# A change to a kernel

A Trainium2 kernel in raw Bass. Each change is traced through the code before it is run; then its result is given, and at the end why.

## The inputs

From the reference program:

~~~python
D_MODEL = 1024
BATCH = 1
SEQ = 256
DEPTH = 2
GRID_W = 64
CTX_LEN = 256
HEAD_DIM = 64
N_HEADS_TOTAL = D_MODEL // HEAD_DIM
A_HEADS = N_HEADS_TOTAL // 2
A_KV_HEADS = A_HEADS // 4
A_REP = A_HEADS // A_KV_HEADS
B_HEADS = N_HEADS_TOTAL // 4
C_HEADS = N_HEADS_TOTAL // 4
DIFF_DIM = HEAD_DIM // 2
WIN_H_MAX = 8
WIN_W = 16
Q_BLOCK = 128
FFN_DIM = ((8 * D_MODEL // 3 + 127) // 128) * 128
ROPE_THETA = 10000.0
EPS = 1e-6
IN_SIZES = (A_HEADS * HEAD_DIM, A_KV_HEADS * HEAD_DIM, A_KV_HEADS * HEAD_DIM,
            B_HEADS * HEAD_DIM, B_HEADS * HEAD_DIM, B_HEADS * HEAD_DIM,
            C_HEADS * HEAD_DIM, C_HEADS * HEAD_DIM, C_HEADS * HEAD_DIM)
IN_COLS = A_HEADS * HEAD_DIM + 2 * A_KV_HEADS * HEAD_DIM + 3 * B_HEADS * HEAD_DIM + 3 * C_HEADS * HEAD_DIM
N_META = 16
BLOCK = 128
N_PAD = BLOCK - N_META
FOX_HEADS = 8
FOX_HEAD_DIM = D_MODEL // 16
FOX_WIDTH = FOX_HEADS * FOX_HEAD_DIM
GLA_HEADS = 4
GLA_WIDTH = D_MODEL // 2
GLA_DK = GLA_DV // 2
def setup_inputs(seed=0):
    out = dict(first_inputs(seed))
    for name, value in second_inputs(seed + 1).items():
        if name != "x":
            out[name + "_2"] = value
    return out
def setup_inputs(seed=0):
    import zlib
    import numpy as np
    out = dict(_drawn_inputs(seed))
    spreads = {}
    factors = {'g_norm1': 8.0,
     'gq_a': 8.0,
     'gk_a': 8.0,
     'gq_b': 8.0,
     'gk_b': 8.0,
     'rpb_b': 8.0,
     'gq_c': 8.0,
     'gk_c': 8.0,
     'lambda_q1': 6.446,
     'lambda_k1': 5.477,
     'lambda_q2': 5.983,
     'lambda_k2': 3.208,
     'g_subln': 22.815,
     'g_norm2': 5.505,
     'conv_b': 5.971,
     'g_gla_out_2': 95.966,
     'g_post_ffn1_2': 24.032,
     'g_pre_ffn2_2': 22.549,
     'g_post_ffn2_2': 45.577,
     'w_alpha_up_2': 4.149,
     'b_alpha_2': 8.0,
     'b_f_2': 64.0,
     'g_pre_ffn1_2': 8.0,
     'g_pre_mix_2': 8.0,
     'g_post_mix_2': 26.657}
    for name, (base, spread) in spreads.items():
        noise = np.random.default_rng([zlib.crc32(name.encode()), seed]).standard_normal(out[name].shape)
        drawn = base * np.exp(spread * noise) if base else spread * noise
        out[name] = __import__('jax').numpy.asarray(drawn.astype(out[name].dtype))
    for name, factor in factors.items():
        out[name] = (out[name] * factor).astype(out[name].dtype)
    return out
~~~

## The kernel

This version passes the check below. Parts that the changes do not touch are left out, as marked.

~~~python
import math
from contextlib import ExitStack
import numpy as np
import concourse.bass as bass
from concourse import mybir
F32 = mybir.dt.float32
F32R = mybir.dt.float32r
I32 = mybir.dt.int32
ALU = mybir.AluOpType
ACT = mybir.ActivationFunctionType
AX = mybir.AxisListType
P = 128
# ... lines 13 to 111 left out
def build_program(nc, io):
# ... lines 113 to 115 left out
    with ctx:
# ... lines 117 to 264 left out
        ps = ctx.enter_context(nc.psum_tensor("ps", [P, 8, BANK], F32))
# ... lines 266 to 387 left out
        fox_copied = sem("fox_copied")
        fox_pv = sem("fox_pv")
        fox_h = sem("fox_h")
        fox_l = sem("fox_l")
        gla_h = sem("gla_h")
        gla_l = sem("gla_l")
        merge_y = sem("merge_y")
        merge_h = sem("merge_h")
        merge_l = sem("merge_l")
        def col(name, layer, i=0):
            r = row[name, layer] + i
            return cols[:, bass.ds(r, 1)]
        def late_lo(l):
            return NMETA if l == 1 else 0
        class Norm:
            def __init__(self, key, idx, T, nsq, nh32, nrstd, kind, layer, which):
                self.idx, self.T, self.kind, self.layer, self.which = idx, T, kind, layer, which
                self.nsq, self.nh32, self.nrstd = nsq, nh32, nrstd
                self.lo = late_lo(layer) if key in ("post_mix", "pre_ffn2", "post_ffn2") else 0
                self.rstd = nrstd[:, 1, self.lo:T]
                self.post = None
        norms = {}
        def add_norm(key, *a):
            norms[key] = Norm(key[0], len(norms), *a)
        for l in range(2):
            add_norm(("n1", l), T1, nsq, nh32, nrstd, "mod", l, 0)
            add_norm(("n2", l), T1 if l == 0 else TX, nsq, nh32, nrstd, "mod", l, 1)
        before = None
        for l in range(2):
            for f in ("ffn1", "mix", "ffn2"):
                opening = before is None
                add_norm(("pre_" + f, l), T2, nsq0 if opening else nsq2, nh322, nrstd0 if opening else nrstd2, "gain", l,
                         "g_pre_" + f + "_2")
                n = norms["pre_" + f, l]
                n.post, n.rstd = before, rstd_mix[:] if f == "mix" else n.nrstd[:, 2, n.lo:]
                add_norm(("post_" + f, l), T2, nsq2, nh322, nrstd2, "post", l, {"ffn1": 0, "mix": 1, "ffn2": 2}[f])
                before = norms["post_" + f, l]
        order = sorted(norms.values(), key=lambda n: n.idx)
        split_before, post_before = {}, {}
        a = b = 0
        for n in order:
            split_before[n.idx], post_before[n.idx] = a, b
            if n.kind == "post":
                b += 1
            else:
                a += 1
        def segments(n):
            if n.T == T1:
                return ((0, TX, 0, X0, X0), (TX, TC, 1, 0, 0))
            return ((0, TX, 0, X0, 0),)
        def xs(k, lo):
            return xT[:, k, X2 + lo:T1]
        class PairStep:
            def __init__(self, l, n, idx, qt, m, ends):
# ... lines 442 to 449 stand in the diff
                q0 = qt * P
                self.q, self.k, self.bias, self.v = [], [], [], []
                for c in range(2):
                    r0, n = 64 * c, 64
                    if p < 4:
                        keys, tile = [h[:, 8, :] for h in (qkH, qkL)] if p // 2 == c else [swapH, swapL], p
                        self.v.append(64 * (p // 2))
                    elif p < 6:
                        keys, tile = [h[:, 5 + p, :] for h in (qkH, qkL)], p
                        self.v.append(P + 64 * (2 * (p - 4) + c))
                        if qt < 2:
                            self.bias.append(bias_b[:, qt, 2 * (p - 4) + c, :])
                    else:
                        keys, tile = [h[:, 5 + p, :] for h in (qkH, qkL)], p
                        self.v.append(384 + 64 * (2 * (p - 6) + c))
                        r0, n = r0 + 32 * m, 32
                    self.q.append([h[r0:r0 + n, tile, q0:q0 + P] for h in (qkH, qkL)])
                    self.k.append([h[r0:r0 + n, self.k0:self.k0 + self.nk] for h in keys])
        PAIRS = (6, 7, 0, 1, 2, 3, 4, 5)
        PAIR_STEPS = (40, 20)
        def pair_steps(l):
            out, tiles = [], 4 if l == 0 else 2
            for idx, p in enumerate(PAIRS):
                maps = 2 if p >= 6 else 1
                for qt in range(tiles):
                    for m in range(maps):
                        out.append(PairStep(l, len(out), idx, qt, m, qt == tiles - 1 and m == maps - 1))
            assert len(out) == PAIR_STEPS[l]
            return out
        def meta_done(l):
            return (meta_read, 1) if l == 0 else (cross_ready, 2)
        GATE_PARTS = ((0, 4), (4, 8), (8, 10), (10, 12), (12, 14), (14, 15), (15, 16))
        def gate_of(l, g):
            return gate_sig, len(GATE_PARTS) * l + [g < j1 for _, j1 in GATE_PARTS].index(True) + 1
        ORDER = mix_order()
        GLA_OUT = [i for i, (kind, _) in enumerate(ORDER) if kind == "gla"]
        class FoxStep:
            def __init__(self, l, i):
                self.i, self.g, self.p, self.qt = i, 12 * l + i, i // FOX_PER[l], i % FOX_PER[l] + l
                self.first = i % FOX_PER[l] == 0
                self.q0, self.m = TILES2[self.qt]
                self.nk = self.q0 + self.m
        def fox_step(l, i):
            return FoxStep(l, i) if 0 <= i < 4 * FOX_PER[l] else None
        def head_tiles(l):
            tq = T1 if l == 0 else TX
            return ([(8, 1, 0, 0, T1), (9, 3, 0, None, T1), (10, 3, 0, None, T1), (11, 5, 1, 1, T1), (12, 5, 1, 1, T1)]
                    + [(6, 4, 1, 1, tq), (7, 4, 1, 1, tq)] + [(t, 0, 0, 0, tq) for t in range(4)]
                    + [(4, 2, 0, None, tq), (5, 2, 0, None, tq)])
        N_HEADT = 13
        ropes_before = [0]
        for t in head_tiles(0):
            ropes_before.append(ropes_before[-1] + (t[3] is not None))
        N_ROPE = ropes_before[-1]
# ... lines 504 to 514 left out
        S = stages
# ... lines 516 to 518 left out
        def presplit(st, s, first):
            return isinstance(s.j, int) and st.n0 + s.j < first.n0 + 2
        def after_tile(st, t):
            g = st.g0 + t
            return bank_free[g % 4], g // 4 + 2
# ... lines 524 to 526 left out
        def _(sp):
# ... lines 528 to 536 left out
            for st in stages.values():
                w = io[st.source[0]][st.source[1]]
                first = st.source[2] if len(st.source) > 2 else 0
                down = st.name.startswith("down")
                for s in steps(sp, st.n, 12 if down else RING):
# ... lines 542 to 549 left out
                    else:
                        size = CH
                        src = w[bass.ds(s.j + first, 1)].rearrange("o p c -> (o p) c")
# ... lines 553 to 559 left out
        def _(pool):
# ... lines 561 to 565 left out
            for l in range(2):
# ... lines 567 to 571 left out
                def attention_tables():
                    pool.dma_start(band[:], io["band"]).then_inc(attn_tables, 16)
                    for qt in range(2):
                        for r in range(2):
                            first = 3 - (2 * qt + r)
                            pool.dma_start(bias_b[64 * r:64 * r + 64, qt].rearrange("p h (k c) -> p h k c", c=64),
                                           io["rpb"][l, :, :, first:first + 4, :]).then_inc(attn_tables, 16)
# ... lines 579 to 596 left out
                for st in pair_steps(l):
# ... lines 598 to 644 left out
        def _(pe):
# ... lines 646 to 689 left out
                        out = ps[:, banks[t // 2 if w == 2 else 0], (t % (4 // w)) * w * P:(t % (4 // w) + 1) * w * P]
                        for k in range(KT):
                            b_h, b_l = wh[:, slot:slot + w, k * P:(k + 1) * P], wl[:, slot:slot + w, k * P:(k + 1) * P]
                            last = product(out, hH[:, k, t0:t0 + P], hL[:, k, t0:t0 + P], b_h, b_l, k == 0, k == KT - 1)
                        if t == len(tiles) - 1:
                            last.then_inc(chunk_used, w)
                        hook(i, t)
            def ada_chunk(bank, t, chunk, pad):
                for k in range(KT):
                    j = 32 * (k % 4)
                    last = pe.matmul(ps[j:j + 32, bank, t * P:(t + 1) * P], pad[:, k, :], chunk[:, k * P:(k + 1) * P],
                                     start=k < 4, stop=k >= 4)
                last.then_inc(ada_used, 1)
            def turn_rows(bank, g, rows):
                for t in range(4):
                    last = pe.matmul(ps[:, bank, bass.ds(g * 8 + 2 * t, 2)], rows[:, t * P:(t + 1) * P], ada_sel[:],
                                     start=True, stop=True)
                last.then_inc(ada_turned, 1)
            def widen(s):
                if s.j:
                    return
                pe.wait_ge(c_turn_ready, 1)
                for v in range(2):
                    for j in range(4):
                        last = pe.transpose(ps[:, 4 + 2 * v, j * P:(j + 1) * P], c_turn[:, v, j, :], ident[:])
                    last.then_inc(c_turned, 1)
            def fold_sums():
                pe.wait_ge(fold_ready, 1)
                pe.wait_ge(c_summed, 2 * NADA)
                for g in range(2):
                    last = pe.matmul(ps[64 * g:64 * g + 64, 7, 0:2 * NADA], fold[:], c_sums[:, g, :], start=True, stop=True)
                last.then_inc(ada_turned, 1)
            def down(st, T, src, p0, lo=0):
                for s in steps(pe, st.n, 12):
                    slot, bank, part = (st.n0 + s.k) % RING, (st.g0 + s.k // 3) % 4, s.k % 3
                    pe.wait_ge(l_split, RING + st.n0 + s.j + 1)
                    if part == 0:
                        pe.wait_ge(bank_free[bank], s.i + (st.g0 + s.k // 3) // 4 + 1)
                    for k in range(DOWN_PARTS[part]):
                        kk = 8 * part + k
                        if s.k < 3 and (kk == 0 or kk >= FT - 2):
                            pe.wait_ge(actL_ready, p0 + (FT - 2 if kk == 0 else kk + 1))
                        last = product(ps[:, bank, lo:T], *tile_w(slot, k), src[0][:, kk, lo:T], src[1][:, kk, lo:T],
                                       kk == 0, kk == FT - 1)
                    last.then_inc(chunk_used, 1)
            def norm(n):
                pe.wait_ge(sq_added, (KT - 2) * (n.idx + 1))
                pe.matmul(ps[:, 5, 0:n.T], ones[:], n.nrstd[:, 0, 0:n.T], start=True, stop=False)
                pe.wait_ge(sq_ready, 8 * n.idx + 8)
                pe.matmul(ps[:, 5, 0:n.T], ones[:], n.nsq[:, 1, 0:n.T], start=False, stop=True).then_inc(ss_ready, 1)
            def late_norm(n):
                pe.wait_ge(sum_ready, n.idx - 3)
                pe.matmul(ps[:, 5, n.lo:T2], ones[:], n.nrstd[:, 0, n.lo:], start=True, stop=False)
                pe.wait_ge(sq_ready, 8 * n.idx + 8)
                pe.matmul(ps[:, 5, n.lo:T2], ones[:], n.nsq[:, KT - 1, n.lo:], start=False, stop=True).then_inc(ss_ready, 1)
            def pair_attention(l):
# ... lines 746 to 751 stand in the diff
                            last = pe.matmul(ps[:, b + c, 0:st.nk], st.q[c][qi], st.k[c][ki], start=not (qi or ki), stop=qi == 1)
                    if st.bias:
                        for c in range(2):
                            last = pe.matmul(ps[:, b + c, 0:TX], ident[:], st.bias[c], start=False, stop=True,
                                             skip_group_check=True)
                    last.then_inc(pair_s, 1)
                def turn(st):
                    pe.wait_ge(pair_scaled, st.g + 1)
                    if st.g >= 1:
                        pe.wait_ge(even_copied, st.g)
                        pe.wait_ge(odd_copied, st.g)
                    for c in range(2):
                        for k0 in range(0, st.nk, P):
                            last = pe.transpose(ps[:, 4 + c, k0:k0 + P], probs[:, st.g % 4, c, k0:k0 + P], ident[:])
                    last.then_inc(pair_pt, 1)
                def values(st):
                    pe.wait_ge(even_copied, st.g + 1)
                    pe.wait_ge(odd_copied, st.g + 1)
                    if l == 0 and st.g == 0:
                        pe.wait_ge(mod_ready, 2)
                    if st.first and st.idx in (2, 3):
                        pe.wait_ge(diff_ln, 2 * l + st.idx - 1)
                    if st.first and st.idx >= 4:
                        pe.wait_ge(pair_l, 6 * l + st.idx - 3)
                    for kt in range(st.nk // P):
                        for c in range(2):
                            last = pe.matmul(ps[64 * c:64 * c + 64, st.bank, st.qt * P:(st.qt + 1) * P],
                                             v_tok[:, st.k0 // P + kt, st.v[c]:st.v[c] + 64],
                                             probsT[:, st.g % 2, c, kt * P:(kt + 1) * P],
                                             start=st.opens and kt == 0, stop=st.closes and kt == st.nk // P - 1)
                    last.then_inc(pair_pv, 1)
                run = pair_steps(l)
                n, tq = len(run), T1 if l == 0 else TX
                def early(i):
                    if i == 0:
# ... lines 787 to 792 stand in the diff
                    if i < n and not run[i].early:
                        scores(run[i])
                    if 3 <= i < n + 3:
                        turn(run[i - 3])
                    if 4 <= i < n + 4:
                        values(run[i - 4])
                    if 6 <= i < n + 6 and run[i - 6].last and run[i - 6].diff:
                        st = run[i - 6]
                        pe.wait_ge(diff_sq, 2 * l + st.idx + 1)
                        pe.matmul(ps[:, st.bank, 0:tq], blocks[:, 0, :], rtmp[:, 0].rearrange("p a t -> p (a t)")[:, 0:tq],
                                  start=True, stop=True).then_inc(diff_ms, 1)
            pe.sem_inc(chunk_used, RING)
            pe.wait_ge(rows_loaded, 16)
            pe.wait_ge(tables_loaded, 16)
            pe.wait_ge(consts_set, 1)
            for g in range(n_rows // P):
                last = pe.transpose(ps[:, g // 4, (g % 4) * P:(g % 4 + 1) * P], rows_in[:, g, :], ident[:])
            last.then_inc(cols_psum, 1)
            pe.wait_ge(lam_prod, 1)
            for l in range(2):
                last = pe.matmul(ps[:, 6, 2 * l:2 * l + 2], ones[:], lam[:, l, 0:2], start=True, stop=True)
            last.then_inc(lam_sum, 1)
            for l in range(2):
                tq = T1 if l == 0 else TX
                n = norms["n1", l]
                if l == 1:
                    norm(n)
                else:
                    pe.wait_ge(silu_c_ready, 1)
                    for j in range(ADA_FIRST):
                        g, slot = j // 4, j % ADA_RING
                        if j % 4 == 0 and g >= 2:
                            pe.wait_ge(ada_row_ready, g - 1)
                        pe.wait_ge(ada_loaded[slot], 16 * (j // ADA_RING + 1))
                        ada_chunk(3 + g % 2, j % 4, ada_raw[:, slot, :], silu_first)
                        if j % 4 == 3 and g >= 1:
                            pe.wait_ge(ada_row_ready, g)
                            turn_rows(7 - (g - 1) % 2, g - 1, ada_rows)
                        if j == 2 * 4 - 1:
                            norm(n)
                        if j == 3 * 4 - 1:
                            first_group(S["k0"], hh_ready, h_ready, 0, T=T1, ks=range(0, 2))
                    first_group(S["k0"], hh_ready, h_ready, 0, T=T1, ks=range(2, 4))
                    pe.wait_ge(ada_row_ready, ADA_FIRST // 4)
                    turn_rows(6, ADA_FIRST // 4 - 1, ada_rows)
                    first_group(S["k0"], hh_ready, h_ready, 0, T=T1, ks=range(4, KT))
                def rest_ada(h):
                    if l == 1:
                        return
                    g = (ADA_FIRST + 2 * h) // 4
                    if h % 2 == 0:
                        pe.wait_ge(ada_row_ready, g)
                        if h:
                            turn_rows(7, g - 1, ada_rows)
                    for j in ada_hook(h):
                        pe.wait_ge(ada_rest_loaded[j % 2], 16 * (h + 1))
                        ada_chunk(6, j % 4, ada_rest[:, j % 2, :], silu_first)
                tiles = head_tiles(l)
                def head_sums(i):
                    _, _, size, _, T = tiles[i]
                    if i == 0:
                        pe.wait_ge(head_tables, 32 * (l + 1))
                    pe.wait_ge(head_sq, N_HEADT * l + i + 1)
                    if i > l:
                        pe.wait_ge(head_ln, N_HEADT * l + i - l)
                    pe.matmul(ps[:, sum_bank(l, i), 0:T], blocks[:, size, :], hsq[:, i % 2, 0:T], start=True, stop=True).then_inc(head_ss, 1)
                def rotated(i):
                    if tiles[i][3] is None:
                        return
                    pe.wait_ge(head_n, N_HEADT * l + i + 1)
                    if ropes_before[i]:
                        pe.wait_ge(roped, roped_by(l, i) - 1)
                    pe.matmul(ps[:, 5, 0:TX], blocks[:, 2, :], qk[:, tiles[i][0], 0:TX], start=True, stop=True).then_inc(rot_ready, 1)
                def in_values(i, t):
                    if i == 0 and t == 3:
                        head_sums(N_HEADT - 1)
                        rest_ada(11)
                        rotated(N_HEADT - 2)
                    if i and t % 2:
                        rest_ada(10 + 2 * i + t // 2)
                        if i == 1 and t == 1:
# ... lines 874 to 880 stand in the diff
                rest_ada(0)
                for i in range(GROUP, N_HEADT):
                    st, s, bank, (_, _, _, _, T) = head_chunk(l, i)
                    slot = (st.n0 + s.j) % RING
                    pe.wait_ge(l_split, RING + st.n0 + s.j + 1)
                    pe.wait_ge(bank_free[bank], (st.g0 + s.j) // 4 + 1)
                    for k in range(KT):
                        last = product(ps[:, bank, 0:T], *tile_w(slot, k), hH[:, k, 0:T], hL[:, k, 0:T], k == 0, k == KT - 1)
                    last.then_inc(chunk_used, 1)
                    head_sums(SUMS[i][0])
                    rest_ada(i - 2)
                    for t in SUMS[i][1:]:
                        head_sums(t)
                    for t in TURNS.get(i, ()):
                        rotated(t)
                attention = pair_attention(l)
                early = next(attention)
                token_major(S[f"v{l}"], [t * P for t in range(4)], in_values)
# ... lines 899 to 905 stand in the diff
                pe.wait_ge(bias_ready, l + 1)
                next(attention, None)
                pe.wait_ge(pair_l, 6 * (l + 1))
                pe.wait_ge(diff_l, 2 * (l + 1))
                feature_major(S[f"out{l}"], tq, peel=1 - l, after=None if l else widen)
                n = norms["n2", l]
                norm(n)
                first_group(S[f"up{l}"], hh_ready, h_ready, 8 * split_before[n.idx], T=tq)
                feature_major(S[f"up{l}"], tq, skip=GROUP)
                down(S[f"down{l}"], tq, (actH, actL), pair0[f"up{l}"])
                if l == 0:
                    fold_sums()
            def mix(l):
                st, n = S[f"mix_{l}"], norms["pre_mix", l]
                def dense(ci):
                    kind, di = ORDER[ci]
                    slot = (st.n0 + ci) % RING
                    pe.wait_ge(l_split, RING + st.n0 + ci + 1)
                    if kind != "dense":
                        out_tiles(kind, di, slot)
                        return
                    bank = di if di < 4 else di % 2
                    if di < 4:
                        pe.wait_ge(bank_free[bank], (st.g0 + di) // 4 + 1)
                    else:
                        pe.wait_ge(mix_evicted, MIX_DENSE * l + (di - 1 if di >= 6 else di - 3))
                    lo = late_lo(l) if di >= FIRST_GR else 0
                    for k in range(KT):
                        last = product(ps[:, bank, lo:T2], *tile_w(slot, k), hH[:, k, lo:T2], hL[:, k, lo:T2], k == 0, k == KT - 1)
                        if ci == GROUP and k == 5:
                            late_norm(n)
                    last.then_inc(chunk_used, 1)
                def out_tiles(kind, j, slot):
                    high, low = (foxHL[:, 0:4], foxHL[:, 4:8]) if kind == "fox" else (glaH[:], glaL[:])
                    pe.wait_ge(*((fox_l, 4 * (l + 1)) if kind == "fox" else (gla_l, l + 1)))
                    for o in range(2):
                        t = 2 * j + o + (8 if kind == "gla" else 0)
                        if t >= 4:
                            pe.wait_ge(out_evicted, 16 * l + t - 3)
                        else:
                            pe.wait_ge(*((fox_max, FOX_END[l]) if t < 2 else (fox_copied, FOX_END[l])))
                        for k in range(4):
                            last = product(ps[:, 2 + t % 4, lo:T2], *tile_w(slot, 4 * o + k), high[:, k, lo:], low[:, k, lo:],
                                           k == 0, k == 3)
                        last.then_inc(chunk_used if o else out_psum, 1)
                def scores(u):
                    if u.i:
                        pe.wait_ge(fox_max, u.g)
                    else:
                        pe.wait_ge(vt_copied, 8 * (l + 1))
                        pe.wait_ge(cum_ready, l + 1)
                        pe.wait_ge(mix_set, l + 1)
                    pe.wait_ge(mix_evicted, MIX_DENSE * l + FIRST_FQK + 2 * u.p + 2)
                    for c in range(2):
                        r = slice(64 * c, 64 * c + 64)
# ... lines 961 to 978 left out
                def values(u):
# ... lines 980 to 982 left out
                    elif u.first:
# ... lines 984 to 1046 left out
                for ci in range(GROUP, MIX):
# ... lines 1048 to 1070 left out
                    if u:
                        scores(u)
# ... lines 1073 to 1107 left out
        def _(act):
# ... lines 1109 to 1152 left out
            def exps(st):
                act.wait_ge(pair_max, st.g + 1)
                if st.g >= 4:
                    act.wait_ge(pair_pt, st.g - 3)
                for c in range(2):
                    last = act.activation(probs[:, st.g % 4, c, 0:st.nk], ps[:, st.scores + c, 0:st.nk], ACT.Exp,
                                          bias=hmax[:, st.g % 2, c:c + 1], accum_out=hsum[:, st.g % 4, c:c + 1])
                last.then_inc(pair_exp, 1)
            def pair_attention(l):
# ... lines 1162 to 1179 left out
                run = pair_steps(l)
                n = len(run)
                for i in range(n + 7):
# ... lines 1183 to 1188 left out
                    if i < n and not run[i].early:
                        exps(run[i])
# ... lines 1191 to 1328 left out
                        for c in range(2):
                            w = sp[0:u.m, u.i % 3, c, 0:u.nk]
                            last = act.activation(w, w, ACT.Exp, bias=hmax[0:u.m, u.i % 2, c:c + 1], scale=-1.0,
                                                  accum_out=hsum[0:u.m, u.i % 4, c:c + 1])
                        last.then_inc(fox_exp, 1)
                    p, rest = divmod(ci - FOX_AT - 3 - FOX_PER[l], FOX_PER[l])
                    if 0 <= p < 4 and rest == 0:
                        act.wait_ge(fox_pv, 12 * l + FOX_PER[l] * (p + 1))
                        act.activation(foxHL[:, p, lo:], ps[:, 6, lo:T2], ACT.Copy).then_inc(fox_h, 1)
                    if ci == SILU_AT:
                        act.wait_ge(mix_evicted, MIX_DENSE * l + FIRST_GATE)
                        act.activation(gr[:, :, lo:], gr[:, :, lo:], ACT.Silu).then_inc(gr_silu, 1)
                    if ci == SILU_AT + 2:
                        act.wait_ge(gla_m, l + 1)
                        act.wait_ge(fox_pv, FOX_END[l])
                        act.activation(glaH[:, :, lo:], gsb[:, :, lo:], ACT.Copy).then_inc(gla_h, 1)
                merged(3)
            act.wait_ge(cols_ready, 1)
            link(act.activation(silu_c[:], cols[:, 0:16].rearrange("p (s k) -> p k s", s=2), ACT.Silu))
            act.activation(silu_first[:, :, 0:2], silu_c[:], ACT.Copy).then_inc(silu_c_ready, 1)
            for l in range(2):
                n = norms["n1", l]
                if l == 0:
                    act.preload_act_table_set("natural_log_exp_and_others")
                    act.wait_ge(lam_sum, 1)
                    act.activation(lam[:, :, 2:4], ps[:, 6, 0:4].rearrange("p (l c) -> p l c", c=2), ACT.Exp).then_inc(lam_exp, 1)
                    for k in range(KT):
                        if k % (KT // 2) == 0:
                            act.wait_ge(x_loaded[k // (KT // 2)], 32)
                        square(n, k)
                    for c in range(AHEAD - 1):
                        split(Stage("", None, 0, 0, 0, 0), Step(0, c, RING), 0)
                root(n)
                tq = T1 if l == 0 else TX
                if l == 0:
                    split(Stage("", None, 0, 0, 0, 0), Step(0, AHEAD - 1, RING), 0)
                modulated(n)
                tiles = head_tiles(l)
                def head_root(i):
                    g, T = N_HEADT * l + i, tiles[i][4]
                    act.wait_ge(head_ss, g + 1)
                    if i >= 2:
                        act.wait_ge(head_n, g - 1)
                    act.activation(hln[:, i % 2, 0:T], ps[:, sum_bank(l, i), 0:T], ACT.Ln, bias=eps_col[:]).then_inc(head_ln, 1)
                    act.wait_ge(head_ln, g + 1)
                    act.activation(hrs[:, i % 2, 0:T], hln[:, i % 2, 0:T], ACT.Exp, scale=-0.5).then_inc(head_rs, 1)
                def head_high(i):
                    t, turned, T = tiles[i][0], tiles[i][3], tiles[i][4]
                    act.wait_ge(head_n, N_HEADT * l + i + 1)
                    if turned is not None:
                        act.wait_ge(roped, roped_by(l, i))
                    act.activation(qkH[:, t, 0:T], qk[:, t, 0:T], ACT.Copy).then_inc(qk_high, 1)
                def after_values(i):
                    if i == 0:
# ... lines 1383 to 1391 stand in the diff
                    split(st, s)
                    wait_tile(st, s)
                    if i == 3:
                        head_root(0)
                    if i == 2:
                        act.activation(qk[:, t, 0:T], ps[:, bank, 0:T], ACT.Copy).then_inc(bank_free[bank], 1)
                        continue
                    if i == 3:
                        act.wait_ge(*after_tile(S[f"k{l}"], 2))
                        act.wait_ge(head_ss, N_HEADT * l + 1)
                        act.activation(hsq[:, 0, 0:T], qk[:, tiles[2][0], 0:T], ACT.Square).then_inc(head_sq, 1)
                    if i >= 3:
                        act.wait_ge(head_ss, N_HEADT * l + i - 1)
                    act.activation(hsq[:, i % 2, 0:T], ps[:, bank, 0:T], ACT.Square).then_inc(head_sq, 1)
                    act.activation(qk[:, t, 0:T], ps[:, bank, 0:T], ACT.Copy).then_inc(bank_free[bank], 1)
                    for t in SUMS.get(i, ())[i == 3:]:
                        head_root(t)
                    for t in TURNS.get(i, ()):
                        head_high(t)
                values_to_sbuf(S[f"v{l}"], v_tok, 4, after_values)
                pair_attention(l)
                def sum_products(c, products):
                    for v in range(2):
                        act.wait_ge(c_product, 2 * c + v + 1)
                        for g in range(2):
                            last = act.activation(products[:, v, g, :], products[:, v, g, :], ACT.Copy,
                                                  accum_out=c_sums[:, g, bass.ds(2 * c + v, 1)])
                        last.then_inc(c_summed, 1)
                n = norms["n2", l]
                for s in steps(act, 8, RING, peel=2):
                    split(S[f"out{l}"], s)
                    if s.j:
                        act.wait_ge(*after_tile(S[f"out{l}"], s.j - 1))
                        square(n, s.j - 1)
                    if l == 0 and s.j == 0:
                        for v in range(2):
                            act.wait_ge(c_turned, v + 1)
                            act.activation(c_wide[:, v, :], ps[:, 4 + 2 * v, :], ACT.Copy).then_inc(c_wide_ready, 1)
                    if l == 0 and s.j in (2, 4, 6):
                        sum_products(s.j // 2 - 1, products_a)
                act.wait_ge(*after_tile(S[f"out{l}"], KT - 1))
                square(n, KT - 1)
                root(n)
                modulated(n)
                st = S[f"up{l}"]
                p0 = pair0[f"up{l}"]
                def round_act(back, j):
                    act.wait_ge(act32_ready, p0 + j + 1)
                    act.activation(actH[:, bass.ds(j, 1), 0:tq].rearrange("p a t -> p (a t)"), act32[:, back % 2, 0:tq],
                                   ACT.Copy).then_inc(actH_ready, 1)
                for s in steps(act, st.n, RING, peel=1, tail=2 * (1 - l)):
                    bank, r, part = (st.g0 + s.k) % 4, (s.k // 2) % 2, s.k % 2
                    pair = s.over(0, 2)
                    split(st, s)
# ... lines 1446 to 1464 left out
                for s in steps(act, 24, 12, peel=2):
                    split(st, s)
                    if s.k % 3 == 2:
                        t = s.j // 3
                        act.wait_ge(*after_tile(st, t))
# ... lines 1470 to 1478 left out
            for l in range(2):
# ... lines 1480 to 1499 left out
                def one(buf, first=0):
                    return lambda s: buf[:, bass.ds(s.j + first, 1), lo:].rearrange("p a t -> p (a t)")
# ... lines 1502 to 1522 left out
        def _(dve):
# ... lines 1524 to 1642 left out
            def largest(st):
                dve.wait_ge(pair_s, st.g + 1)
                dve.tensor_reduce(hmax[:, st.g % 2, :], ps[:, st.scores:st.scores + 2, 0:st.nk], AX.X, ALU.max,
                                  negate=True).then_inc(pair_max, 1)
            def pair_attention(l):
                tq = T1 if l == 0 else TX
                crs = rtmp[:, 1].rearrange("p a t -> p (a t)")[:, 0:tq]
                run = pair_steps(l)
                n = len(run)
                for i in range(n + 7):
# ... lines 1653 to 1657 left out
                    if i < n and not run[i].early:
# ... lines 1659 to 1905 left out
            for l in range(2):
# ... lines 1907 to 1956 left out
                        shifted(n, 2 * g)
                        shifted(n, 2 * g + 1)
                        if g < 2:
                            ada_rows_of(g + 2, 3 + g % 2)
                    dve.sem_inc(mod_ready, 1)
                else:
                    norm(norms["n1", 1], before_scale=lambda: modulation(0, NADA, ADA_GROUPS))
                tiles = head_tiles(l)
                def head_scaled(i):
                    t, gcol, _, _, T = tiles[i]
                    dve.wait_ge(head_rs, N_HEADT * l + i + 1)
                    dve.scalar_tensor_tensor(qk[:, t, 0:T], qk[:, t, 0:T], qgain[:, l, gcol:gcol + 1], hrs[:, i % 2, 0:T],
                                             ALU.mult, ALU.mult).then_inc(head_n, 1)
                def head_roped(i):
                    t, which = tiles[i][0], tiles[i][3]
                    if which is None:
                        return
                    b = ropes_before[i] % 2
                    dve.wait_ge(rot_ready, roped_by(l, i))
                    dve.tensor_tensor(rtmp[:, b, 0], qk[:, t, 0:TX], rope[:, 2 * which], ALU.mult)
                    link(dve.tensor_tensor(rtmp[:, b, 1], ps[:, 5, 0:TX], rope[:, 2 * which + 1], ALU.mult))
                    dve.tensor_tensor(qk[:, t, 0:TX], rtmp[:, b, 0], rtmp[:, b, 1], ALU.add).then_inc(roped, 1)
                def head_low(i):
                    t, T = tiles[i][0], tiles[i][4]
                    dve.wait_ge(qk_high, N_HEADT * l + i + 1)
                    dve.tensor_tensor(qkL[:, t, 0:T], qk[:, t, 0:T], qkH[:, t, 0:T].bitcast(F32), ALU.subtract).then_inc(qk_low, 1)
                for i in range(N_HEADT):
                    st, s, _, _ = head_chunk(l, i)
                    if i >= GROUP:
                        rest_rows(i - 3)
                    split(st, s)
                    for t in TURNS.get(i - 1, ()):
                        head_low(t)
                    for t in SUMS.get(i, ())[:1]:
                        head_scaled(t)
                    for t in TURNS.get(i, ()):
                        head_roped(t)
                    for t in SUMS.get(i, ())[1:]:
                        head_scaled(t)
                    if i == N_HEADT - 1:
                        dve.wait_ge(attn_tables, 16 * 5 * (l + 1))
                        for qt in range(2):
                            v = bias_b[:, qt]
                            last = dve.tensor_tensor(v, v, band[:].unsqueeze(1).to_broadcast([P, 4, TX]), ALU.min)
                        last.then_inc(bias_ready, 1)
                st = S[f"v{l}"]
                split(st, Step(0, 0, RING))
                head_low(N_HEADT - 3)
                head_scaled(N_HEADT - 1)
                head_roped(N_HEADT - 2)
                head_low(N_HEADT - 2)
                rest_rows(11)
                split(st, Step(0, 1, RING))
                head_roped(N_HEADT - 1)
# ... lines 2011 to 2017 stand in the diff
                split(st, Step(0, 4, RING))
                if l == 0:
                    modulation(ADA_FIRST, NADA, ADA_GROUPS)
                pair_attention(l)
                if l == 0:
                    for v in range(2):
                        tiles_of = silu_c[:].rearrange("p (s j) c -> p c j s", s=2)[:, v]
                        last = dve.tensor_copy(c_turn[:, v].rearrange("p j (s f) -> p j s f", s=2),
                                               tiles_of.unsqueeze(3).to_broadcast([P, 4, 2, 64]))
                    last.then_inc(c_turn_ready, 1)
                    dve.tensor_reduce(fold[:], ident[:].rearrange("p (s f) -> p f s", s=2), AX.X, ALU.add).then_inc(fold_ready, 1)
                tq = T1 if l == 0 else TX
                def in_out(t):
                    if t >= 2:
                        add_square(norms["n2", l])
                def in_down(t):
                    if t >= 2:
                        add_square(norms["n1", 1])
                add_gated(S[f"out{l}"], l, 16, tq, RING, then=in_out)
                norm(norms["n2", l])
                st = S[f"up{l}"]
                p0 = pair0[f"up{l}"]
                segs = tq // TX
                def rest_act(back, j):
                    dve.wait_ge(actH_ready, p0 + j + 1)
                    one = (slice(None), bass.ds(j, 1), slice(0, tq))
                    dve.tensor_tensor(actL[one].rearrange("p a t -> p (a t)"), act32[:, back % 2, 0:tq],
                                      actH[one].rearrange("p a t -> p (a t)").bitcast(F32), ALU.subtract).then_inc(actL_ready, 1)
                for s in steps(dve, st.n, RING, peel=1):
                    bank, r, part = (st.g0 + s.k) % 4, (s.k // 2) % 2, s.k % 2
                    pair = s.over(0, 2)
                    split(st, s)
                    g = 2 * p0 + s.j
                    dve.wait_ge(conv_mid, g + 1)
                    w0 = row["conv_w", l] + FT * part
                    y = conv[:, r, part, 0:tq].rearrange("p (s t) -> p s t", s=segs)
                    v = ps[:, bank, 0:tq].rearrange("p (s t) -> p s t", s=segs)
                    dve.scalar_tensor_tensor(y[:, :, 1:TX], v[:, :, 0:TX - 1], cols[:, bass.ds(pair + w0, 1)],
                                             y[:, :, 1:TX], ALU.mult, ALU.add).then_inc(conv_tap, 1)
                    dve.wait_ge(conv_tap, g + 1)
                    ins = dve.scalar_tensor_tensor(y[:, :, 0:TX - 1], v[:, :, 1:TX], cols[:, bass.ds(pair + w0 + 88, 1)],
                                                   y[:, :, 0:TX - 1], ALU.mult, ALU.add)
                    ins.then_inc(bank_free[bank], 1)
                    if part == 1:
                        dve.drain()
                        dve.sem_inc(conv_done, 1)
                        if not (isinstance(pair, int) and pair == 0):
                            rest_act(s.k // 2 + 1, pair - 1)
                        dve.wait_ge(silu_ready, p0 + pair + 1)
                        dve.tensor_tensor(act32[:, r, 0:tq], conv[:, r, 0, 0:tq], conv[:, r, 1, 0:tq],
                                          ALU.mult).then_inc(act32_ready, 1)
                rest_act(FT - 1, FT - 1)
                add_gated(S[f"down{l}"], l, 40, tq, 12, then=last_rest if l else in_down)
            rest(norms["pre_ffn1", 0], KT - 1)
# ... lines 2072 to 2192 left out
    both = lambda w: np.stack([packed(w[l]) for l in range(2)])
# ... lines 2194 to 2227 left out
~~~

## The check

Each version is built for the chip and then run in the instruction-level simulator with its race detector on. The run must end, and the outputs must be finite and agree with the reference within bounds. A version can fail by a data race, a semaphore race, a deadlock, NaN or inf, wrong values, a read of memory that it has not written, or a refusal by the build. The simulator fills memory that was never written with NaN and refuses most reads of bytes that still belong to an earlier tile. The race detector takes semaphore waits and drains, with what follows from them, as order. Queue order serves between TensorE's matmuls and transposes, except in the row-tile case below; on another engine it does not order a compute instruction's write after an earlier compute instruction's read, whatever the distance. It also counts as data races, when nothing orders them, two engines on one PSUM bank and 32-partition quadrant, reads included; two matmuls from different row tiles of one tiling mode into one bank and quadrant; and two Pool instructions in which different Q7 cores both read or both write the same 16 partitions, the cores being counted from each operand's start partition. A wait on an engine's compute instruction covers its earlier compute instructions. Most reads of SBUF or PSUM bytes last written under another tensor's name are refused, padding included.

## Change 1, to the kernel above

~~~diff
--- before.py
+++ after.py
@@ -442,8 +442,8 @@
                 p = PAIRS[idx]
                 self.p, self.idx, self.qt, self.diff, self.m = p, idx, qt, p >= 6, m
                 self.n, self.g, self.bank = n, PAIR_STEPS[0] * l + n, 6 + idx % 2
-                self.early = n <= l
-                self.scores = 4 + 2 * n if self.early else 2 * (n % 2)
+                self.early = n <= 1
+                self.scores = 4 if n == 0 else 6 if l and n == 1 else 2 * ((n + l) % 2)
                 self.nk, self.k0 = (T1, 0) if qt < 2 else (TC, TX)
                 self.opens, self.closes = m == 0, p < 6 or m == 1
                 self.first, self.last = qt == 0 and m == 0, ends
@@ -746,6 +746,8 @@
                 def scores(st):
                     if st.n >= 4 or st.n + l == 3:
                         pe.wait_ge(pair_exp, st.g - 1)
+                    if st.n == 2 + l:
+                        pe.wait_ge(*after_tile(S[f"v{l}"], 4))
                     b = st.scores
                     for qi, ki in ((0, 0), (0, 1), (1, 0)):
                         for c in range(2):
@@ -787,6 +789,8 @@
                         pe.wait_ge(qk_low, N_HEADT * l + 6)
                         pe.wait_ge(roped, N_ROPE * (l + 1))
                         pe.wait_ge(head_ln, N_HEADT * (l + 1))
+                    for t in range(3 * i):
+                        pe.wait_ge(*after_tile(S[f"v{l}"], t))
                     scores(run[i])
                 yield early
                 for i in range(n + 7):
@@ -874,7 +878,7 @@
                             rotated(N_HEADT - 1)
                     if i == 1 and t == 3:
                         early(0)
-                    if l == 1 and i == 2 and t == 0:
+                    if i == 2 and t == 1 - l:
                         early(1)
                 if l == 1:
                     first_group(S["k1"], hh_ready, h_ready, 8 * split_before[n.idx], T=T1)
@@ -899,7 +903,7 @@
                 if l == 0:
                     pe.wait_ge(ada_row_ready, ADA_GROUPS)
                     turn_rows(7, ADA_GROUPS - 1, ada_rows)
-                for t in range(5):
+                for t in range(4):
                     pe.wait_ge(*after_tile(S[f"v{l}"], t))
                 pe.wait_ge(qk_low, N_HEADT * (l + 1))
                 pe.wait_ge(swap_ready, 64 * (l + 1))
@@ -1383,9 +1387,8 @@
                         head_root(N_HEADT - 1)
                     if i < 2:
                         head_high(N_HEADT - 2 + i)
-                    if i == 1:
-                        for st in pair_steps(l)[:l + 1]:
-                            exps(st)
+                    if i >= 1:
+                        exps(pair_steps(l)[i - 1])
                 act.preload_act_table_set("natural_log_exp_and_others")
                 for i in range(N_HEADT):
                     st, s, bank, (t, _, _, _, T) = head_chunk(l, i)
@@ -2011,7 +2014,7 @@
                 rest_rows(13)
                 split(st, Step(0, 2, RING))
                 head_low(N_HEADT - 1)
-                for first in pair_steps(l)[:l + 1]:
+                for first in pair_steps(l)[:2]:
                     largest(first)
                 split(st, Step(0, 3, RING))
                 rest_rows(15)
~~~

### Trace

1. The diff, hunk by hunk.
   - `PairStep`: `early` becomes `n <= 1` in both layers. The `scores` banks become 4 for n=0, 6 for layer 1's n=1, and otherwise `2 * ((n + l) % 2)`.
   - PE `scores`: adds a wait on `after_tile(v, 4)` at `st.n == 2 + l`.
   - PE `early(i)`: adds waits on v tiles 0 to 2 when i=1.
   - `in_values`: `early(1)` runs at group 2, t=1 in layer 0 and t=0 in layer 1.
   - PE before the main attention loop: waits on tiles 0 to 3 instead of 0 to 4.
   - ACT `after_values`: `exps` of step 0 at i=1 and of step 1 at i=2.
   - DVE: `largest` for two steps in both layers.

2. Score banks by hand; each step writes `b` and `b+1`. Layer 0: n=0 uses 4,5; n=1 uses 2,3; n=2 uses 0,1; n=3 uses 2,3; n=4 uses 0,1. Layer 1: n=0 uses 4,5; n=1 uses 6,7; n=2 uses 2*(3%2)=2, so 2,3; n=3 uses 0,1; n=4 uses 2,3.

3. Banks of the v tiles. `after_tile` gives `bank_free[g % 4]` with `g = st.g0 + t`. The lines setting `g0` are left out, but tile counts follow from printed lines. `N_HEADT = 13` head tiles come first. The v stage has five tiles (the old loop was `range(5)`). `out` has 8. `up` has two parts for each of FT=22, so 44. `down` has 24 chunks at three per tile, so 8. One layer is 13+5+8+44+8 = 78, which is 2 mod 4. With v0 following the 13 head tiles, g0=13 and its tiles sit in banks 1,2,3,0,1. For v1, g0=91, giving banks 3,0,1,2,3.

4. Can layer 0's early step 1 write over a v tile? It uses banks 2,3, which hold tiles 1 and 2. `for t in range(3 * i)` with i=1 waits for tiles 0, 1 and 2 to be evacuated. Group 2 is then writing tile 4 (groups being two banks, two banks, one bank), in bank 1. The banks are disjoint, so this closes with the added wait.

5. Layer 0, n=2 uses banks 0,1, holding tile 3 (bank 0) and tiles 0 and 4 (bank 1). `range(4)` covers tiles 0 to 3, and `st.n == 2 + l` gives 2, so tile 4 is waited for before the first matmul. At n=3, `st.n + l == 3` waits `pair_exp >= 2`, so step 1's exponentials have left banks 2,3. Layer 0 holds on banks.

6. Could layer 0's new early step deadlock? DVE blocks in `largest(first)` for step 1 until `pair_s >= 2`, before `split(st, Step(0, 3, RING))`. PE reaches `early(1)` after group 2's t=1 product. Layer 1 of the passing code already had `largest` for two steps at this point and `early(1)` after group 2's t=0, so group 2's weights do not depend on splits 3 or 4. Within the same hook, `rest_ada(14)` comes first and needs `ada_row_ready`. DVE's `rest_rows(13)` precedes `largest`, and its inputs come from `rest_ada(13)` at group 1. ACT evacuates the first two groups, then blocks in `exps` of step 0, which needs only `early(0)` and `largest` of step 0. No cycle is visible in the printed lines.

7. Are step 1's operands ready in layer 0? Step 1 is p=6, qt=0, m=1: the same query tile 6 and key tile 11 as step 0, at rows 32 to 63 and 96 to 127. The waits at i=0 cover these. Its two row tiles go to different banks, 2 and 3. This closes.

8. Layer 1, n=2, the middle trip. It writes banks 2,3. In step 3's map bank 2 holds tile 3 and bank 3 holds tiles 0 and 4. Which waits precede it? `range(4)` covers tiles 0 to 3. The added line fires at `st.n == 3`, not at 2. `st.n + l == 3` holds, so PE waits `pair_exp >= 41`, step 0's exponentials.
   On ACT, `exps(pair_steps(l)[i - 1])` for step 0 runs at i=1, before group 2's evacuation, so that increment says nothing about tile 4. The other waits before the loop are `qk_low`, `swap_ready` and those of `early`. The printed ones name head tiles and early v tiles, none tile 4.

9. So PE may issue `pe.matmul(ps[:, b + c, 0:st.nk], ...)` with c=1 into bank 3 while ACT still copies tile 4 out of bank 3 into `v_tok`. Is there an indirect order? `turn(run[0])` first occurs at i=3, after this step, and `values` at i=4. DVE's `largest` of step 2 follows the matmul. ACT's `exps` of step 1 is issued after tile 4's copy, but PE waits for it only from n=4 (`pair_exp >= 43`). PE queue order covers the tile 4 matmuls, not ACT's read. The Trainium skill's PSUM page says two engines on one bank and quadrant at once collide, with no hardware arbitration.

10. Does the formula support this map? At n=3 layer 1 waits for tile 4 yet writes banks 0,1, which hold tiles 1 and 2, already covered. The wait therefore sits one step after the write needing it. With `n % 2` instead of `(n + l) % 2`, layer 1's n=3 would use banks 2,3 and the wait would match. The added `+ l` breaks the pairing.

11. A second place: layer 1 n=3 has no `pair_exp` wait, since n<4 and n+l=4. `largest` of step 3 writes `hmax[:, 1, :]`, which `exps` of step 1 reads. That `exps` now runs after tile 4's copy, so the tile 4 wait no longer covers it. DVE's waits in `pair_attention` are left out, so this stays open.

12. Weighing. Slot reuse from n=4 on is guarded by `pair_exp`. Layer 0 closes throughout. The leading fault is layer 1 step 2 writing bank 3 without an order after ACT's read of v tile 4. It rests on the derived `g0` of 91, which agrees with layer 0's waits and with the placement at `2 + l`. The forecast is that the race detector reports a PSUM access in layer 1.

Verdict before the run: it fails with a data race (chance of passing: 12 in 100).

### Result

The version failed with a data race.

~~~text
PsumBankConflict: PSUM bank conflict (core 0): PE WRITE(ps) and the earlier Activation READ(ps) both use PSUM bank 3, partitions 0-31, and nothing orders them: the earlier instruction is Activation instruction #756 and engine PE is only synchronized with Activation instructions through #755.
Prior Instruction I-14846 : ACT Activation out=[dt.float32@v_tok_87_set+1664:[[2560, 128], [640, 2], [1, 256]]] in=[dt.float32@ps_set+1536:[[4096, 128], [1, 512]], 0, 1, 0] func=ActivationFunctionType.Copy  update:S[bank_free3]++1
Current Instruction I-6047 :  PE Matmult out=[dt.float32@ps_set+1536:[[4096, 128], [1, 512]]] in=[dt.float32r@qkH_97_set+431616:[[6656, 32], [1, 512]], dt.float32r@qkH_97_set+429184:[[6656, 32], [1, 128]]] start_tensor_calc=True stop_tensor_calc=False tile_size=(32, 128) tile_position=(64, 0) 
~~~

## Trying a fix

Steps 8 to 10 found it: activation #756 is tile 4's copy from bank 3; the `tile_position=(64, 0)` matmul is layer 1 step 2. The bank map must match the `2 + l` wait, so `n % 2` returns. For step 11, `pair_exp` must cover layer 1 step 3 too.

~~~diff
--- before.py
+++ after.py
@@ -444,5 +444,5 @@
                 self.n, self.g, self.bank = n, PAIR_STEPS[0] * l + n, 6 + idx % 2
                 self.early = n <= 1
-                self.scores = 4 if n == 0 else 6 if l and n == 1 else 2 * ((n + l) % 2)
+                self.scores = 4 if n == 0 else 6 if l and n == 1 else 2 * (n % 2)
                 self.nk, self.k0 = (T1, 0) if qt < 2 else (TC, TX)
                 self.opens, self.closes = m == 0, p < 6 or m == 1
@@ -745,5 +745,5 @@
             def pair_attention(l):
                 def scores(st):
-                    if st.n >= 4 or st.n + l == 3:
+                    if st.n >= 2:
                         pe.wait_ge(pair_exp, st.g - 1)
                     if st.n == 2 + l:
~~~

Layer 1 step 2 now writes banks 0,1, whose tiles 1 and 2 are waited for; step 3 writes 2,3 after the tile 4 wait. Layer 0 keeps its banks. The wider `pair_exp` wait orders each `hmax` slot's reader before the matmul that `largest` waits for. It counts only exponentials of early steps at steps 2 and 3, so no cycle shows. Left-out DVE and ACT lines remain the risk. Chance of passing: 85 in 100.

The patched version passed the check.

The run confirms the bank cure (not run on a chip): layer 1 step 2 leaves tile 4's bank alone. `st.n >= 2` adds a wait at layer 0 step 2 and layer 1 step 3, but new order only at the latter: at layer 0 step 2 the wait for tile 4 already covers step 0's exponentials, which ACT issues before that tile's copy. "`pair_exp` must cover layer 1 step 3" is unproven: it guesses at left-out DVE waits. Layer 1's `early(1)` writes banks 6,7, so its `range(3 * i)` waits serve no v bank.

## Why change 1 failed

The rule comes from the check, and the Trainium skill's PSUM page agrees: two engines on one bank and 32-partition quadrant must be ordered. Before the change `range(5)` covered all v tiles ahead of the main loop.

A run on the chip is open to the same fault: the skill's page says the hardware neither arbitrates nor stalls, and scores could overwrite v values not yet copied (not run).

The trace in hindsight. Steps 8 and 9 decided it. Step 3's `g0` of 91, built on left-out lines, is borne out by `bank_free3`. Step 8's list of the other waits before the loop leaves out the printed `pe.wait_ge(bias_ready, l + 1)`. DVE raises `bias_ready` at the last head tile, before the v stage, so that wait does not cover tile 4 and the step's conclusion stands.

Step 4 is false in "two banks, two banks, one bank" and in "Group 2 is then writing tile 4". The copy's `+1664` is 2*640 + 384: columns 384 to 639 for token tiles 2,3 make tile 4 the second bank of a two-bank group, so the last group takes two banks, not one. At t=1 layer 0 is writing tile 3, bank 0. Banks 2,3 stay disjoint, so its closing stands.

Step 6's view of ACT's order was partly a guess. The failing run did not report step 11's `hmax` doubt, and the patched version closes it with a `pair_exp` wait, whether or not the left-out DVE waits already did.

To carry over. When a change alters which PSUM banks a step uses or moves an evacuation wait to a chosen step, tabulate per layer each bank's last tile and the wait that precedes its first new write.
